# Normed mixer of bidirectional gated linear attention and gated short convolution

A Trainium2 kernel in Tile, and a series of changes to it. Each change is traced through the code, then its result is given.

The kernel normalises and transposes `x`, splits it and the weights into high and low F32R parts, and computes the input projections mostly as three matmuls per product; `pair` does most of them with seven block products over the blocks `hb` and `t1` to `t4`. Attention projections, gate sums and convolution results go to DRAM tiles, and the head loop then reads the first two back to run both attention directions, carrying states `s0` and `s1`. The output projection is a set of `out_part` generators, advanced by `more` in units of three matmuls and interleaved with the head loop. Tiles come from tagged pools with a fixed number of slots, and pools that are never open together share SBUF. The opening runs in the written order per engine (`tc.manual_schedule()`); elsewhere the scheduler reorders ready work under tracked dependences.

## The reference

~~~python
import jax, jax.numpy as jnp
from jax import lax
import numpy as np
D_MODEL = 1024
BATCH = 1
SEQ = 1024
DEPTH = 1
GLA_HEADS = 4
GLA_DK = 128
GLA_DV = 256
GLA_QK_W = GLA_HEADS * GLA_DK
GLA_V_W = GLA_HEADS * GLA_DV
GATE_RANK = 16
GATE_NORM = 16.0
CHUNK = 64
CONV_W = 1024
CONV_WIDTH = 3
MIX_W = GLA_V_W + CONV_W
SPLITS = [GLA_QK_W, GLA_QK_W, GLA_V_W, GLA_V_W, GATE_RANK, GATE_RANK,
          CONV_W, CONV_W, CONV_W, CONV_W]
IN_W = sum(SPLITS)
EPS = 1e-6
kernel_name = "hybrid_gla_shortconv_parallel_heads"
def rmsnorm(x, g):
    xf = x.astype(jnp.float32)
    y = xf * lax.rsqrt(jnp.mean(xf * xf, axis=-1, keepdims=True) + EPS)
    return (y * g.astype(jnp.float32)).astype(x.dtype)
def gla_direction(q, k, v, g, strict):
    bsz, nh, s, dk = q.shape
    dv = v.shape[-1]
    n = s // CHUNK
    q = q.reshape(bsz, nh, n, CHUNK, dk)
    k = k.reshape(bsz, nh, n, CHUNK, dk)
    v = v.reshape(bsz, nh, n, CHUNK, dv)
    g = g.reshape(bsz, nh, n, CHUNK, dk)
    b = jnp.cumsum(g, axis=3)
    b_ref = b[:, :, :, CHUNK // 2:CHUNK // 2 + 1, :]
    att = jnp.einsum('bhncd,bhnjd->bhncj', q * jnp.exp(b - b_ref), k * jnp.exp(b_ref - b))
    mask = jnp.tril(jnp.ones((CHUNK, CHUNK), dtype=bool), k=-1 if strict else 0)
    att = jnp.where(mask, att, 0.0)
    o_intra = jnp.einsum('bhncj,bhnjv->bhncv', att, v)
    b_last = b[:, :, :, -1:, :]
    q_in = q * jnp.exp(b)
    k_out = k * jnp.exp(b_last - b)
    decay_chunk = jnp.exp(b_last[:, :, :, 0, :])
    xs = (jnp.moveaxis(q_in, 2, 0), jnp.moveaxis(k_out, 2, 0),
          jnp.moveaxis(v, 2, 0), jnp.moveaxis(decay_chunk, 2, 0))
    def step(state, inp):
        qc, kc, vc, dc = inp
        o = jnp.einsum('bhcd,bhdv->bhcv', qc, state)
        state = dc[..., None] * state + jnp.einsum('bhcd,bhcv->bhdv', kc, vc)
        return state, o
    s0 = jnp.zeros((bsz, nh, dk, dv), jnp.float32)
    _, o_inter = lax.scan(step, s0, xs)
    o = o_intra + jnp.moveaxis(o_inter, 0, 2)
    return o.reshape(bsz, nh, s, dv)
def to_heads(t, d):
    bsz, s, _ = t.shape
    return t.reshape(bsz, s, -1, d).transpose(0, 2, 1, 3)
def hybrid_mixer(h, w_in, w_gk_f, b_gk_f, w_gk_b, b_gk_b, gla_norm_g, conv_w, conv_b, w_out):
    bsz, s, _ = h.shape
    proj = jnp.einsum('bsd,de->bse', h, w_in)
    idx = np.cumsum(SPLITS)[:-1].tolist()
    (q, k, v, z_a, lr_f, lr_b, b_gate, c_gate, h_c, z_c) = jnp.split(proj, idx, axis=-1)
    f32 = jnp.float32
    q = to_heads(q.astype(f32), GLA_DK) * (GLA_DK ** -0.5)
    k = to_heads(k.astype(f32), GLA_DK)
    v = to_heads(v.astype(f32), GLA_DV)
    g_f = jax.nn.log_sigmoid(jnp.einsum('bsr,re->bse', lr_f.astype(f32), w_gk_f.astype(f32))
                             + b_gk_f.astype(f32)) / GATE_NORM
    g_b = jax.nn.log_sigmoid(jnp.einsum('bsr,re->bse', lr_b.astype(f32), w_gk_b.astype(f32))
                             + b_gk_b.astype(f32)) / GATE_NORM
    g_f = to_heads(g_f, GLA_DK)
    g_b = to_heads(g_b, GLA_DK)
    o_fwd = gla_direction(q, k, v, g_f, strict=False)
    flip = lambda t: jnp.flip(t, axis=2)
    o_bwd = flip(gla_direction(flip(q), flip(k), flip(v), flip(g_b), strict=True))
    o = o_fwd + o_bwd
    o = o * lax.rsqrt(jnp.mean(o * o, axis=-1, keepdims=True) + EPS) * gla_norm_g.astype(f32)
    y_a = o.transpose(0, 2, 1, 3).reshape(bsz, s, GLA_V_W)
    y_a = (y_a * jax.nn.silu(z_a.astype(f32))).astype(h.dtype)
    u = c_gate * h_c
    up = jnp.pad(u, ((0, 0), (1, 1), (0, 0)))
    conv = (conv_w[0] * up[:, :-2] + conv_w[1] * up[:, 1:-1] + conv_w[2] * up[:, 2:]) + conv_b
    y_c = b_gate * conv * jax.nn.silu(z_c)
    y = jnp.concatenate([y_a, y_c.astype(h.dtype)], axis=-1)
    return jnp.einsum('bse,ed->bsd', y, w_out)
def setup_inputs(seed: int = 0) -> dict:
    key = jax.random.key(seed)
    ks = jax.random.split(key, 14)
    nrm = lambda k_, shp, sc: jax.random.normal(k_, shp, jnp.float32) * sc
    return {
        "x": nrm(ks[0], (BATCH, SEQ, D_MODEL), 1.0),
        "norm_g": 1.0 + nrm(ks[1], (DEPTH, D_MODEL), 0.02),
        "w_in": nrm(ks[2], (DEPTH, D_MODEL, IN_W), D_MODEL ** -0.5),
        "w_gk_f": nrm(ks[3], (DEPTH, GATE_RANK, GLA_QK_W), GATE_RANK ** -0.5),
        "b_gk_f": nrm(ks[4], (DEPTH, GLA_QK_W), 0.1),
        "w_gk_b": nrm(ks[5], (DEPTH, GATE_RANK, GLA_QK_W), GATE_RANK ** -0.5),
        "b_gk_b": nrm(ks[6], (DEPTH, GLA_QK_W), 0.1),
        "gla_norm_g": 1.0 + nrm(ks[7], (DEPTH, GLA_DV), 0.02),
        "conv_w": nrm(ks[8], (DEPTH, CONV_WIDTH, CONV_W), CONV_WIDTH ** -0.5),
        "conv_b": nrm(ks[9], (DEPTH, CONV_W), 0.02),
        "w_out": nrm(ks[10], (DEPTH, MIX_W, D_MODEL), MIX_W ** -0.5),
        "final_g": 1.0 + nrm(ks[11], (D_MODEL,), 0.02),
    }
def reference(x, norm_g, w_in, w_gk_f, b_gk_f, w_gk_b, b_gk_b, gla_norm_g, conv_w, conv_b, w_out, final_g):
    for layer in range(DEPTH):
        h = rmsnorm(x, norm_g[layer])
        x = x + hybrid_mixer(h, w_in[layer], w_gk_f[layer], b_gk_f[layer], w_gk_b[layer],
                             b_gk_b[layer], gla_norm_g[layer], conv_w[layer], conv_b[layer],
                             w_out[layer])
    return rmsnorm(x, final_g)
_drawn_inputs = setup_inputs
def setup_inputs(seed=0):
    import zlib
    import numpy as np
    out = dict(_drawn_inputs(seed))
    spreads = {}
    factors = {'b_gk_f': 5.01, 'b_gk_b': 4.845, 'gla_norm_g': 7.649, 'conv_b': 7.898, 'final_g': 2.83}
    for name, (base, spread) in spreads.items():
        noise = np.random.default_rng([zlib.crc32(name.encode()), seed]).standard_normal(out[name].shape)
        drawn = base * np.exp(spread * noise) if base else spread * noise
        out[name] = __import__('jax').numpy.asarray(drawn.astype(out[name].dtype))
    for name, factor in factors.items():
        out[name] = (out[name] * factor).astype(out[name].dtype)
    return out
~~~

## The kernel

This version passes the check below.

~~~python
from contextlib import ExitStack
import concourse.bass as bass
import concourse.tile as tile
from concourse import mybir
from concourse.masks import make_identity
from concourse._compat import with_exitstack
F32 = mybir.dt.float32
F32R = mybir.dt.float32r
I32 = mybir.dt.int32
BF16 = mybir.dt.bfloat16
AF = mybir.ActivationFunctionType
ALU = mybir.AluOpType
PSUM = bass.MemoryType.PSUM
DRAM = bass.MemoryType.DRAM
P = 128
S = 1024
D = 1024
NH = 4
DK = 128
DV = 256
RANK = 16
CH = 64
CW = 1024
EPS = 1e-6
GN = 16.0
NT = S // P
ND = D // P
Q0, K0, V0, Z0, L0 = 0, 512, 1024, 2048, 3072
CB0 = 3104
CC0, CX0, CZ0 = CB0 + CW, CB0 + 2 * CW, CB0 + 3 * CW
@with_exitstack
def tile_hybrid_gla_shortconv(ctx, tc, x, norm_g, w_in, w_gk_f, b_gk_f, w_gk_b, b_gk_b,
                              gla_norm_g, conv_w, conv_b, w_out, final_g, out):
    nc = tc.nc
    V, A, G, T = nc.vector, nc.scalar, nc.gpsimd, nc.tensor
    x = x[0]
    out = out[0]
    w_in = w_in[0].rearrange("(c p) e -> p c e", p=P)
    w_out = w_out[0].rearrange("(c p) e -> p c e", p=P)
    const = ctx.enter_context(tc.tile_pool(name="const", bufs=1))
    stat = ctx.enter_context(tc.tile_pool(name="stat", bufs=4))
    dram = ctx.enter_context(tc.tile_pool(name="dram", bufs=1, space=DRAM))
    front = ExitStack()
    hp = front.enter_context(tc.tile_pool(name="hp", bufs=1, reuse_waits="tile"))
    ws = ctx.enter_context(tc.tile_pool(name="ws", bufs=3, side="right", reuse_waits="tile"))
    pj = ctx.enter_context(tc.tile_pool(name="pj", bufs=2, space=PSUM, reuse_waits="tile"))
    pq = front.enter_context(tc.tile_pool(name="pq", bufs=2, space=PSUM, reuse_waits="tile"))
    b_dram = [[dram.tile([P, S], F32, name=f"b_dram{h}{d}") for d in range(2)] for h in range(NH)]
    q_dram = [dram.tile([P, S], F32, name=f"q_dram{h}") for h in range(NH)]
    k_dram = [dram.tile([P, S], F32, name=f"k_dram{h}") for h in range(NH)]
    v_dram = [dram.tile([P, NT, DV], F32, name=f"v_dram{h}") for h in range(NH)]
    z_dram = [dram.tile([P, 2, S], F32, name=f"z_dram{h}") for h in range(NH)]
    yc_dram = dram.tile([P, NT, S], F32, name="yc_dram")
    ya_dram = dram.tile([P, NH * 2, S], F32, name="ya_dram")
    first, vst = ExitStack(), ExitStack()
    vw = vst.enter_context(tc.tile_pool(name="vw", bufs=4, side="right", reuse_waits="tile"))
    xp = first.enter_context(tc.tile_pool(name="xp", bufs=1, reuse_waits="tile"))
    xts = []
    def load_x(t):
        xt = xp.tile([P, D], F32, name=f"xt{t}")
        nc.sync.dma_start(xt, x[t * P:(t + 1) * P, :])
        xts.append(xt)
    def weights(src):
        r = ws.tile([P, ND, P], F32, name="raw")
        r = r.rearrange("p c e -> p (c e)").rearrange("p (c e) -> p c e", e=src.shape[2])
        nc.sync.dma_start(r, src)
        return r
    def load_v(h, i):
        return weights(w_in[:, 4 * i:4 * i + 4, V0 + h * DV:V0 + (h + 1) * DV])
    g_row = xp.tile([1, D], F32, name="g_row")
    nc.sync.dma_start(g_row, norm_g)
    load_x(0)
    v_raw0 = [load_v(0, 0)]
    load_x(1)
    v_raw0.append(load_v(0, 1))
    for t in range(2, NT):
        load_x(t)
    lr_w = xp.tile([P, ND, 2 * RANK], F32, name="lr_w")
    nc.sync.dma_start(lr_w, w_in[:, :, L0:L0 + 2 * RANK])
    gk = xp.tile([P, NH * DK], F32, name="gk")
    for d, wg in enumerate((w_gk_f, w_gk_b)):
        for r in range(4):
            o = d * 64 + r * RANK
            nc.sync.dma_start(gk[o:o + RANK], wg[0])
    ident = const.tile([P, P], F32, name="ident")
    make_identity(nc, ident)
    ones = xp.tile([1, P], F32, name="ones")
    G.memset(ones, 1.0)
    mhalf = const.tile([P, 1], F32, name="mhalf")
    G.memset(mhalf, -0.5)
    smask = const.tile([P, 512], F32, name="smask")
    G.memset(smask, 1.0)
    G.memset(smask.rearrange("p (c t) -> p c t", t=CH)[:, :, 0:1], 0.0)
    mask_f = const.tile([P, P], F32, name="mask_f")
    mask_b = const.tile([P, P], F32, name="mask_b")
    G.memset(mask_f, 1.0)
    G.memset(mask_b, 1.0)
    G.affine_select(out=mask_f, in_=mask_f, pattern=[[1, P]], compare_op=ALU.is_ge,
                    fill=0.0, base=0, channel_multiplier=-1)
    G.affine_select(out=mask_b, in_=mask_b, pattern=[[-1, P]], compare_op=ALU.is_gt,
                    fill=0.0, base=0, channel_multiplier=1)
    G.memset(mask_f[0:CH, CH:P], 0.0)
    G.memset(mask_b[CH:P, 0:CH], 0.0)
    mask_f_i = mask_f.bitcast(I32)
    mask_b_i = mask_b.bitcast(I32)
    bgk = const.tile([P, 2, NH], F32, name="bgk")
    gng = const.tile([P, 2], F32, name="gng")
    cw = const.tile([P, 3, NT], F32, name="cw")
    cb = const.tile([P, NT], F32, name="cb")
    with nc.allow_non_contiguous_dma(reason="small vectors by partition"):
        nc.sync.dma_start(bgk[:, 0, :], b_gk_f[0].rearrange("(c p) -> p c", p=P))
        nc.sync.dma_start(bgk[:, 1, :], b_gk_b[0].rearrange("(c p) -> p c", p=P))
        nc.sync.dma_start(gng, gla_norm_g[0].rearrange("(c p) -> p c", p=P))
        nc.sync.dma_start(cb, conv_b[0].rearrange("(c p) -> p c", p=P))
        for t in range(3):
            nc.sync.dma_start(cw[:, t, :], conv_w[0, t].rearrange("(c p) -> p c", p=P))
    gng_h = const.tile([P, 2], F32, name="gng_h")
    V.tensor_scalar(gng_h, gng, 0.5 * DV ** 0.5, None, ALU.mult)
    def inv_rms(ss, eps_n):
        rs = stat.tile([P, 1], F32, name="rs", bufs=6)
        V.tensor_scalar(rs, ss, eps_n, None, ALU.add)
        G.tensor_tensor(rs, rs, mhalf, ALU.pow)
        return rs
    def split(hi, lo, src, e_hi=A, e_lo=G):
        (e_hi.copy if e_hi is A else e_hi.tensor_copy)(hi, src)
        e_lo.tensor_tensor(lo, src, hi.bitcast(F32), ALU.subtract)
    def block(pool, name):
        return tuple(pool.tile([P, 4, 512], F32R, name=f"{name}_{n}") for n in ("hi", "lo"))
    hb = [[block(hp, f"h{d}{s_}") for s_ in range(2)] for d in range(2)]
    lrw = xp.tile([P, ND, P], F32R, name="lrw")
    y_pair = lambda: (ws.tile([P, 4, P], F32R, name="y_hi"), ws.tile([P, 4, P], F32R, name="y_lo"))
    fl = lambda a: a.rearrange("p c t -> p (c t)")
    def bank():
        return pj.tile([P, 512], F32, name="out")
    def scale_of(t):
        sq = xp.tile([P, D], BF16, name="sq", bufs=2)
        ss = stat.tile([P, 1], F32, name="ss")
        A.activation(sq, xts[t], AF.Square, accum_out=ss)
        return inv_rms(ss, D * EPS)
    def scale_x(t, rs):
        for o in (0, 512):
            sl = slice(o, o + 512)
            V.scalar_tensor_tensor(xts[t][:, sl], xts[t][:, sl], rs, gb[:, sl], ALU.mult, ALU.mult)
    def turn_x(t):
        for d in range(2):
            ps = pq.tile([P, 512], F32, name=("pa", "pb", "pc")[(2 * t + d) % 3])
            for c in range(4):
                T.transpose(ps[:, c * P:(c + 1) * P], xts[t][:, (4 * d + c) * P:(4 * d + c + 1) * P], ident)
            hi, lo = (b[:, :, t % 4 * P:(t % 4 + 1) * P] for b in hb[d][t // 4])
            ps = ps.rearrange("p (c t) -> p c t", t=P)
            A.copy(hi, ps)
            V.tensor_tensor(lo, ps, hi.bitcast(F32), ALU.subtract)
    def h_tile(part, c, t):
        return hb[c // 4][t // 4][part][:, c % 4, t % 4 * P:(t % 4 + 1) * P]
    def split_v(raw, e_hi=A, e_lo=G):
        pr = tuple(vw.tile([P, 4, DV], F32R, name=f"v_{n}") for n in ("hi", "lo"))
        split(*pr, raw, e_hi, e_lo)
        return pr
    def mul_v(ps, t, wv, part):
        a, w_ = ((0, 0), (1, 0), (0, 1))[part]
        for c in range(ND):
            T.matmul(ps, h_tile(a, c, t), wv[c // 4][w_][:, c % 4, :], start=part == 0 and c == 0,
                     stop=part == 2 and c == ND - 1)
    def store_v(h, t, ps):
        n = ps.shape[1] // DV
        vt = fl(ws.tile([P, 4, P], F32, name="s", bufs=2))[:, 0:n * DV]
        A.copy(vt, ps)
        nc.sync.dma_start(v_dram[h][:, t:t + n, :], vt.rearrange("p (t e) -> p t e", e=DV))
    with tc.manual_schedule():
        gb = xp.tile([P, D], F32, name="gb")
        def spread_g(o):
            ps = bank()
            T.matmul(ps, ones, g_row[:, o:o + 512], start=True, stop=True)
            V.tensor_scalar(gb[:, o:o + 512], ps, D ** 0.5, None, ALU.mult)
        spread_g(0)
        rs = [scale_of(0)]
        spread_g(512)
        scale_x(0, rs[0])
        sq1 = scale_of(1)
        wv = [split_v(v_raw0[0], V)]
        turn_x(0)
        wv.append(split_v(v_raw0[1], V, V))
        scale_x(1, sq1)
        for t in range(NT):
            ps = bank()[:, 0:DV]
            mul_v(ps, t, wv, 0)
            if t + 2 < NT:
                rs = scale_of(t + 2)
            if t == 0:
                mul_v(ps, t, wv, 1)
            if t + 1 < NT:
                turn_x(t + 1)
            if t + 2 < NT:
                scale_x(t + 2, rs)
            if t > 0:
                mul_v(ps, t, wv, 1)
            mul_v(ps, t, wv, 2)
            store_v(0, t, ps)
        lrw6 = lrw.rearrange("p c (d r z k) -> p c d r z k", d=2, r=2, z=2)
        src = lr_w.rearrange("p c (d k) -> p c d k", d=2)
        for r in range(2):
            split(lrw6[:, :, :, r, 0], lrw6[:, :, :, r, 1], src, V, V)
    wv = [split_v(load_v(1, i)) for i in range(2)]
    gk_hi, gk_lo = (fl(a) for a in y_pair())
    split(gk_hi, gk_lo, gk, V, V)
    lr = [fl(a) for a in y_pair()]
    for half in range(2):
        lps = bank()
        for c in range(ND):
            for j in range(2):
                T.matmul(lps, lrw[:, c, :], hb[c // 4][half][j][:, c % 4, :],
                         start=c == 0 and j == 0, stop=c == ND - 1 and j == 1)
        A.copy(lr[half], lps)
        for o in (32, 96):
            V.tensor_tensor(lr[half][o:o + 32], lps[o:o + 32], lr[half][o:o + 32].bitcast(F32), ALU.subtract)
    first.close()
    tp = front.enter_context(tc.tile_pool(name="tp", bufs=1, reuse_waits="tile"))
    gt = vst.enter_context(tc.tile_pool(name="gt", bufs=5, reuse_waits="tile"))
    def values(h, wv):
        for t in (4, 6, 0, 2):
            ps = bank()
            for i in range(2):
                for part in range(3):
                    mul_v(ps[:, i * DV:(i + 1) * DV], t + i, wv, part)
            store_v(h, t, ps)
            yield
    t1, t2, t3 = (block(tp, f"t{i}") for i in (1, 2, 3))
    def f_tile():
        return gt.tile([P, 512], F32, name="f")
    def joined(blk, c):
        f = f_tile()
        V.tensor_tensor(f, blk[0].bitcast(F32)[:, c], blk[1].bitcast(F32)[:, c], ALU.add)
        return f
    def minus(a, b_, blk, c, f):
        V.tensor_tensor(f, a, b_, ALU.subtract)
        split(blk[0][:, c], blk[1][:, c], f)
    def sums():
        for c in range(4):
            f01, f00, f11 = (joined(hb[d][s_], c) for d, s_ in ((0, 1), (0, 0), (1, 1)))
            minus(f01, f00, t1, c, f00)
            minus(f11, f01, t3, c, f01)
            minus(f11, f00, t2, c, f11)
            yield
    beside = sums()
    for h in range(1, NH):
        w_next = [split_v(load_v(h + 1, i)) for i in range(2)] if h + 1 < NH else None
        for _ in values(h, wv):
            next(beside, None)
        wv = w_next
    t4 = block(hp, "h01")
    for c in range(4):
        f = joined(t2, c)
        minus(joined(hb[1][0], c), f, t4, c, f)
    vst.close()
    wk = front.enter_context(tc.tile_pool(name="wk", bufs=2, reuse_waits="tile"))
    b00, b11, b10 = hb[0][0], hb[1][1], hb[1][0]
    def part(src):
        hi = ws.tile([P, 4, P], F32R, name="a_hi", bufs=9)
        lo = ws.tile([P, 4, P], F32R, name="a_lo", bufs=9)
        split(hi, lo, src)
        return hi, lo
    def tmp():
        return wk.tile([P, 512], F32, name="tmp", bufs=9)
    def pair(col0, col1, take):
        raw = [weights(w_in[:, :, col:col + P]) for col in (col0, col1)]
        a00, a01, a10, a11 = raw[0][:, 0:4], raw[0][:, 4:8], raw[1][:, 0:4], raw[1][:, 4:8]
        def comb(x0, x1, op):
            f = ws.tile([P, 4, P], F32, name="s", bufs=2)
            V.tensor_tensor(f, x0, x1, op)
            return f
        o00 = part(a00)
        s1 = comb(a10, a11, ALU.add)
        s2 = comb(s1, a00, ALU.subtract)
        os2 = part(s2)
        os1 = part(s1)
        V.tensor_tensor(a10, a00, a10, ALU.subtract)
        os3 = part(a10)
        o01 = part(a01)
        o11 = part(a11)
        V.tensor_tensor(a01, a01, s2, ALU.subtract)
        os4 = part(a01)
        def product(ps, a, b_, start, stop):
            for k in range(4):
                for j, (x0, x1) in enumerate(((0, 0), (0, 1), (1, 0))):
                    T.matmul(ps, a[x0][:, k, :], b_[x1][:, k, :], start=start and k == 0 and j == 0,
                             stop=stop and k == 3 and j == 2, skip_group_check=not start)
        pa, pb, pc = (pq.tile([P, 512], F32, name=n) for n in ("pa", "pb", "pc"))
        product(pa, o00, b00, True, True)
        p1 = tmp()
        A.copy(p1, pa)
        product(pb, os2, t2, True, True)
        V.tensor_tensor(p1, pb, p1, ALU.add)
        product(pc, os1, t1, True, True)
        u = tmp()
        V.tensor_tensor(u, pc, p1, ALU.add)
        product(pa, o01, b10, False, True)
        take(0, 0, pa)
        product(pb, os3, t3, True, True)
        c11 = tmp()
        V.tensor_tensor(c11, pb, u, ALU.add)
        take(1, 1, c11)
        product(pc, os4, b11, True, True)
        V.tensor_tensor(u, pc, u, ALU.add)
        take(0, 1, u)
        product(pb, o11, t4, False, True)
        V.tensor_tensor(p1, pb, p1, ALU.add)
        take(1, 0, p1)
    def to_dram(dsts):
        def take(e, half, ap):
            sl = slice(half * 512, half * 512 + 512)
            if (e, half) == (0, 0):
                t_ = tmp()
                A.copy(t_, ap)
                ap = t_
            nc.sync.dma_start(dsts[e][:, sl], ap)
        return take
    def silu2_to_dram(dst):
        def take(e, half, ap):
            th = tmp()
            A.activation(th, ap, AF.Tanh, scale=0.5)
            V.scalar_tensor_tensor(th, th, 1.0, ap, ALU.add, ALU.mult)
            nc.sync.dma_start(dst[:, e, half * 512:half * 512 + 512], th)
        return take
    def gates(h, d):
        bias = bgk[:, d, h:h + 1]
        dr = slice(d * 64, d * 64 + 64)
        b = wk.tile([P, S + 2], F32, name="u", bufs=3)[:, 0:S]
        ms = []
        for half in range(2):
            ps = bank()
            for i, w in enumerate((gk_hi, gk_lo)):
                T.matmul(ps, w[dr, h * DK:(h + 1) * DK], lr[half][dr], start=i == 0, stop=i == 1)
            m = tmp()
            A.activation(b[:, half * 512:half * 512 + 512], ps, AF.Abs, bias=bias)
            V.tensor_scalar(m, ps, bias, 0.0, ALU.add, ALU.min)
            ms.append(m)
        A.activation(b, b, AF.Exp, scale=-1.0)
        A.activation(b, b, AF.Ln, bias=1.0)
        for half, m in enumerate(ms):
            b_ = b[:, half * 512:half * 512 + 512]
            V.tensor_tensor(m, m, b_, ALU.subtract)
            if d == 0:
                V.tensor_tensor_scan(b_, smask, m, 0.0, ALU.mult, ALU.add)
            else:
                V.tensor_tensor_scan(b_[:, ::-1], smask, m[:, ::-1], 0.0, ALU.mult, ALU.add)
        nc.sync.dma_start(b_dram[h][d], b)
    def conv_u(j):
        u = wk.tile([P, S + 2], F32, name="u", bufs=3)
        G.memset(u[:, 0:1], 0.0)
        G.memset(u[:, S + 1:S + 2], 0.0)
        kept = {}
        def take(e, half, ap):
            o = half * 512
            if (e, half) == (0, 0):
                t_ = tmp()
                A.copy(t_, ap)
                ap = t_
            kept[e, half] = ap
            if (1 - e, half) in kept:
                G.tensor_tensor(u[:, 1 + o:513 + o], kept[0, half], kept[1, half], ALU.mult)
        pair(CC0 + j * P, CX0 + j * P, take)
        return u
    def conv_y(j, u):
        ys = []
        for o in (0, 512):
            y = tmp()
            A.activation(y, u[:, 1 + o:513 + o], AF.Identity, bias=cb[:, j:j + 1], scale=cw[:, 1, j:j + 1])
            V.scalar_tensor_tensor(y, u[:, o:512 + o], cw[:, 0, j:j + 1], y, ALU.mult, ALU.add)
            V.scalar_tensor_tensor(y, u[:, 2 + o:514 + o], cw[:, 2, j:j + 1], y, ALU.mult, ALU.add)
            ys.append(y)
        seen = []
        def take(e, half, ap):
            y = ys[half]
            if e == 0:
                th = wk.tile([P, 512], F32, name="th")
                A.activation(th, ap, AF.Tanh, scale=0.5)
                V.scalar_tensor_tensor(th, th, 1.0, ap, ALU.add, ALU.mult)
                V.scalar_tensor_tensor(y, th, 0.5, y, ALU.mult, ALU.mult)
            else:
                G.tensor_tensor(y, ap, y, ALU.mult)
            seen.append(half)
            if seen.count(half) == 2:
                nc.sync.dma_start(yc_dram[:, j, half * 512:half * 512 + 512], y)
        pair(CZ0 + j * P, CB0 + j * P, take)
    for j in range(CW // P):
        conv_y(j, conv_u(j))
        gates(j // 2, j % 2)
    for h in range(NH):
        pair(Q0 + h * DK, K0 + h * DK, to_dram((q_dram[h], k_dram[h])))
        pair(Z0 + h * DV, Z0 + h * DV + P, silu2_to_dram(z_dram[h]))
    front.close()
    resp = ctx.enter_context(tc.tile_pool(name="resp", bufs=1, reuse_waits="tile"))
    gl = ExitStack()
    st = gl.enter_context(tc.tile_pool(name="st", bufs=2, reuse_waits="tile"))
    dq = gl.enter_context(tc.tile_pool(name="dq", bufs=2, reuse_waits="tile"))
    hd = gl.enter_context(tc.tile_pool(name="hd", bufs=2, reuse_waits="tile"))
    hx = gl.enter_context(tc.tile_pool(name="hx", bufs=2, reuse_waits="tile"))
    pg = gl.enter_context(tc.tile_pool(name="pg", bufs=1, space=PSUM, reuse_waits="tile"))
    GS = 2
    SH = (1, 1, 1, 1, 1), (2, 2, 2, 2, 2)
    res = [resp.tile([P, D], F32, name=f"res{t}") for t in range(NT)]
    fg = resp.tile([P, D], F32, name="fg")
    def out_part(row0, turn, last=False):
        wc = []
        for j in range(4):
            raw = weights(w_out[:, row0 + j, :].rearrange("p (c e) -> p c e", e=P))
            wc.append([part(raw[:, 4 * dh:4 * dh + 4]) for dh in range(2)])
        for t in range(NT):
            y = turn(t)
            while y is None:
                yield False
                y = turn(t)
            yh, yl = y
            if row0 == NT:
                xr = fl(weights(x[t * P:(t + 1) * P, :].rearrange("p (c e) -> p c e", e=P)))
            for dh in range(2):
                cs = slice(dh * 512, dh * 512 + 512)
                ps = bank()
                for j in range(4):
                    wh, wl = (fl(w) for w in wc[j][dh])
                    for i, (a, w) in enumerate(((yh, wh), (yh, wl), (yl, wh))):
                        T.matmul(ps, a[:, j, :], w, start=j == 0 and i == 0, stop=j == 3 and i == 2)
                    if j == 3:
                        V.tensor_tensor(res[t][:, cs], ps, (xr if row0 == NT else res[t])[:, cs], ALU.add)
                        if last:
                            finish(t, dh)
                    yield True
    def stored(y_dram, n0):
        def turn(t):
            raw = ws.tile([P, 4, P], F32, name="s", bufs=2)
            nc.sync.dma_start(raw, y_dram[:, n0:n0 + 4, t * P:(t + 1) * P])
            y = y_pair()
            split(*y, raw)
            return y
        return turn
    fss = {}
    def finish(t, dh):
        r = res[t][:, dh * 512:dh * 512 + 512]
        f = fg[:, dh * 512:dh * 512 + 512]
        sq = resp.tile([P, 512], BF16, name="fsq")
        ss = fss[t, dh] = stat.tile([P, 1], F32, name="fss", bufs=6)
        A.activation(sq, r, AF.Square, accum_out=ss)
        if dh == 0:
            V.tensor_tensor(r, r, f, ALU.mult)
            V.tensor_scalar(ss, ss, D * EPS, None, ALU.add)
            return
        rs = inv_rms(ss, fss[t, 0])
        r0 = res[t][:, 0:512]
        A.activation(r0, r0, AF.Copy, scale=rs)
        nc.sync.dma_start(out[t * P:(t + 1) * P, 0:512], r0)
        V.scalar_tensor_tensor(r, r, rs, f, ALU.mult, ALU.mult)
        nc.sync.dma_start(out[t * P:(t + 1) * P, 512:D], r)
    def load_head(h):
        r = {}
        r["b5"] = []
        for d in (1, 0):
            b = hd.tile([P, S], F32, name=f"b{d}")
            nc.sync.dma_start(b, b_dram[h][d])
            r["b5"].insert(0, b.rearrange("p (r c t) -> p r c t", c=2, t=CH))
            if d == 1:
                k = hd.tile([P, S], F32, name="k")
                nc.sync.dma_start(k, k_dram[h])
                v = hd.tile([P, NT, DV], F32, name="v")
                nc.sync.dma_start(v, v_dram[h])
        q = hx.tile([P, S], F32, name="q")
        nc.sync.dma_start(q, q_dram[h])
        r["q"], r["k"] = (a.rearrange("p (r c t) -> p r c t", c=2, t=CH) for a in (q, k))
        r["v"] = v
        r["sz"] = []
        return r
    def load_z(h, r):
        for half in range(2):
            z = hx.tile([P, 2, 512], F32, name="z", bufs=3)
            nc.sync.dma_start(z, z_dram[h][:, :, half * 512:half * 512 + 512])
            r["sz"].append(z)
    def decays(r):
        r["dc"], r["dp"] = [], []
        for d in range(2):
            dc = st.tile([P, NT, 2], F32, name=f"dc{d}")
            A.activation(dc, r["b5"][d][:, :, :, (CH - 1) * (1 - d)], AF.Exp, scale=1.0 / GN)
            dp = st.tile([P, NT], F32, name=f"dp{d}")
            V.tensor_tensor(dp, dc[:, :, 0], dc[:, :, 1], ALU.mult)
            r["dc"].append(dc)
            r["dp"].append(dp)
        r["kx"] = hx.tile([P, NT, 2, CH], F32, name="kx")
        r["sb"] = [None] * NT
    def start_head(h):
        r = load_head(h)
        decays(r)
        return r
    def to_last(r, d, rs, last):
        b = r["b5"][d]
        e = dq.tile([P, GS, 2, CH], F32, name="e")
        V.tensor_tensor(e, b[:, rs], b[:, rs, :, last:last + 1].to_broadcast([P, GS, 2, CH]), ALU.subtract)
        A.activation(e, e, AF.Exp, scale=-1.0 / GN)
        return e
    def prep_b(r, r0):
        rs = slice(r0, r0 + GS)
        e = to_last(r, 1, rs, 0)
        kx, k4 = r["kx"], r["k"][:, rs]
        ko = dq.tile([P, GS, 2, CH], F32, name="ko1")
        V.tensor_tensor(kx[:, rs, 1], k4[:, :, 1], e[:, :, 1], ALU.mult)
        V.tensor_tensor(ko[:, :, 0], k4[:, :, 0], e[:, :, 0], ALU.mult)
        V.tensor_tensor(ko[:, :, 1], kx[:, rs, 1], r["dc"][1][:, rs, 0:1].to_broadcast([P, GS, CH]), ALU.mult)
        return ko
    def prep_f(r, r0, g):
        rs = slice(r0, r0 + GS)
        q4, k4, kx, dc = r["q"][:, rs], r["k"][:, rs], r["kx"], r["dc"]
        g.update(qt=[], kt=[], qs=[])
        qx = dq.tile([P, GS, 2, CH], F32, name="qx")
        for d, ref in ((0, CH // 2), (1, CH - 1 - CH // 2)):
            b = r["b5"][d]
            dd = dq.tile([P, GS, 2, CH], F32, name="dd", bufs=1)
            V.tensor_tensor(dd, b[:, rs], b[:, rs, :, ref:ref + 1].to_broadcast([P, GS, 2, CH]), ALU.subtract)
            qq = dq.tile([P, GS, 2, CH], F32, name=f"qt{d}")
            kk = dq.tile([P, GS, 2, CH], F32, name=f"kt{d}")
            A.activation(qq, dd, AF.Exp, scale=1.0 / GN)
            A.activation(kk, dd, AF.Exp, scale=-1.0 / GN)
            yield
            G.tensor_tensor(qq, qq, q4, ALU.mult)
            G.tensor_tensor(kk, kk, k4, ALU.mult)
            e = dq.tile([P, GS, 2, CH], F32, name="e")
            A.activation(e, b[:, rs], AF.Exp, scale=1.0 / GN)
            yield
            near, far = (0, 1) if d == 0 else (1, 0)
            ss = dq.tile([P, GS, 2, CH], F32, name=f"qs{d}")
            V.tensor_tensor(ss[:, :, near], q4[:, :, near], e[:, :, near], ALU.mult)
            V.tensor_tensor(qx[:, :, far], q4[:, :, far], e[:, :, far], ALU.mult)
            V.tensor_tensor(ss[:, :, far], qx[:, :, far],
                            dc[d][:, rs, near:near + 1].to_broadcast([P, GS, CH]), ALU.mult)
            g["qt"].append(qq)
            g["kt"].append(kk)
            g["qs"].append(ss)
            yield
        e = to_last(r, 0, rs, CH - 1)
        yield
        ko = dq.tile([P, GS, 2, CH], F32, name="ko0")
        V.tensor_tensor(kx[:, rs, 0], k4[:, :, 0], e[:, :, 0], ALU.mult)
        V.tensor_tensor(ko[:, :, 1], k4[:, :, 1], e[:, :, 1], ALU.mult)
        V.tensor_tensor(ko[:, :, 0], kx[:, rs, 0], dc[0][:, rs, 1:2].to_broadcast([P, GS, CH]), ALU.mult)
        g.update(qx=qx, ko=ko)
        yield
    def scores(r, g, t):
        i = t % GS
        pa = pg.tile([P, 3, P], F32, name="pa", bufs=2)
        T.matmul(pa[:, 0], fl(r["kx"][:, t]), fl(g["qx"][:, i]), start=True, stop=True)
        T.matmul(pa[:, 1], fl(g["kt"][0][:, i]), fl(g["qt"][0][:, i]), start=True, stop=True)
        T.matmul(pa[:, 2], fl(g["kt"][1][:, i]), fl(g["qt"][1][:, i]), start=True, stop=True)
        at = dq.tile([P, P], F32, name="at")
        V.tensor_copy(at, pa[:, 0])
        V.copy_predicated(at, mask_f_i, pa[:, 1])
        V.copy_predicated(at, mask_b_i, pa[:, 2])
        return at
    def output(r, g, t, at, s_f):
        i = t % GS
        o = pg.tile([P, DV], F32, name="po")
        mm = []
        if r["sb"][t] is not None:
            mm.append((fl(g["qs"][1][:, i]), r["sb"][t]))
        if s_f is not None:
            mm.append((fl(g["qs"][0][:, i]), s_f))
        mm.append((at, r["v"][:, t]))
        for j, (l, m) in enumerate(mm):
            T.matmul(o, l, m, start=j == 0, stop=j == len(mm) - 1)
        sq = dq.tile([P, DV], BF16, name="osq", bufs=1)
        ss = stat.tile([P, 1], F32, name="oss")
        A.activation(sq, o, AF.Square, accum_out=ss)
        on = dq.tile([P, DV], F32, name="on")
        A.activation(on, o, AF.Copy, scale=inv_rms(ss, DV * EPS * DK))
        return on
    def store(h, r, py, t, on):
        i = t % GS
        if i == 0:
            py[0] = pg.tile([P, 2, GS * P], F32, name="py")
        for e2 in range(2):
            T.transpose(py[0][:, e2, i * P:(i + 1) * P], on[:, e2 * P:(e2 + 1) * P], ident)
        if i == GS - 1:
            r0 = t + 1 - GS
            yt = dq.tile([P, 2, GS * P], F32, name="yt")
            for e2 in range(2):
                o4 = r0 % 4 * P
                V.scalar_tensor_tensor(yt[:, e2], py[0][:, e2], gng_h[:, e2:e2 + 1],
                                       r["sz"][r0 // 4][:, e2, o4:o4 + GS * P], ALU.mult, ALU.mult)
            if h < NH - 1:
                nc.sync.dma_start(ya_dram[:, h * 2:h * 2 + 2, r0 * P:(r0 + GS) * P], yt)
                return
            for j in range(GS):
                raw = ws.tile([P, 4, P], F32, name="s", bufs=2)
                nc.sync.dma_start(raw[:, 0:2], ya_dram[:, 2 * h - 2:2 * h, (r0 + j) * P:(r0 + j + 1) * P])
                y = y_last[r0 + j] = y_pair()
                for k, src in ((0, raw[:, 0:2]), (2, yt[:, :, j * P:(j + 1) * P])):
                    split(y[0][:, k:k + 2], y[1][:, k:k + 2], src)
    def turns(items):
        pk = pg.tile([P, 2, P], F32, name="pk")
        ks = dq.tile([P, 2, P], F32, name="ks")
        for r, t, d, kt in items:
            T.transpose(pk[:, d], kt, ident)
            A.copy(ks[:, d], pk[:, d])
        return ks
    def states(items, ks, s_f):
        pu = pg.tile([P, 2, DV], F32, name="pu")
        for r, t, d, kt in items:
            T.matmul(pu[:, d], ks[:, d], r["v"][:, t], start=True, stop=True)
        for r, t, d, kt in items:
            s = st.tile([P, DV], F32, name=f"s{d}", bufs=(2, NT + 1)[d])
            old = s_f if d == 0 else r["sb"][t]
            if old is None:
                V.tensor_copy(s, pu[:, d])
            else:
                V.scalar_tensor_tensor(s, old, r["dp"][d][:, t:t + 1], pu[:, d], ALU.mult, ALU.add)
            if d == 0:
                s_f = s
            else:
                r["sb"][t - 1] = s
        return s_f
    y_last = {}
    parts = [out_part(NT, stored(yc_dram, 0)), out_part(NT + 4, stored(yc_dram, 4)),
             out_part(0, stored(ya_dram, 0)), out_part(4, y_last.get, True)]
    def more(n=1):
        while n > 0 and parts:
            done = next(parts[0], None)
            if done is None:
                parts.pop(0)
            elif done:
                n -= 1
            else:
                return
    more(8)
    nc.sync.dma_start(fg, final_g.partition_broadcast(P))
    V.tensor_scalar(fg, fg, D ** 0.5, None, ALU.mult)
    heads = [start_head(0)]
    ko1 = {}
    for t in range(NT - 1, 0, -1):
        if t % GS == GS - 1:
            ko1[0, t // GS] = prep_b(heads[0], t + 1 - GS)
        items = [(heads[0], t, 1, fl(ko1[0, t // GS][:, t % GS]))]
        ks = turns(items)
        more(3)
        states(items, ks, None)
        more(3)
        if t == 4:
            load_z(0, heads[0])
    gs = {(0, 0): {}}
    for _ in prep_f(heads[0], 0, gs[0, 0]):
        pass
    at = {(0, 0): scores(heads[0], gs[0, 0], 0)}
    heads.append(start_head(1))
    ons = []
    py = [None]
    ahead = iter(())
    for h in range(NH):
        r = heads[h]
        nxt = heads[h + 1] if h + 1 < NH else None
        s_f = None
        if nxt is not None:
            load_z(h + 1, nxt)
        for t in range(NT):
            n = h * NT + t
            if t % GS == 0:
                for _ in ahead:
                    pass
                m = n // GS + 1
                if m < NH * NT // GS:
                    hh, gg = divmod(m, NT // GS)
                    gs[hh, gg] = {}
                    ahead = prep_f(heads[hh], gg * GS, gs[hh, gg])
                if nxt is not None:
                    tb = NT - 1 - t
                    ko1[h + 1, tb // GS] = prep_b(nxt, tb + 1 - GS)
            share = list(SH[0] if nxt is not None else SH[1])
            def step(k=2):
                more(share.pop(0))
                for _ in range(k):
                    next(ahead, None)
            g = gs[h, t // GS]
            on = output(r, g, t, at[h, t], s_f)
            step()
            items = []
            if t < NT - 1:
                items.append((r, t, 0, fl(g["ko"][:, t % GS])))
            tb = NT - 1 - t
            if nxt is not None and tb > 0:
                items.append((nxt, tb, 1, fl(ko1[h + 1, tb // GS][:, tb % GS])))
            ks = turns(items) if items else None
            if ons:
                store(*ons.pop())
            step()
            step(0)
            if items:
                s_f = states(items, ks, s_f)
            step(0 if t % 2 == 0 else 4)
            ons.append((h, r, py, t, on))
            if n + 1 < NH * NT:
                hh, tt = divmod(n + 1, NT)
                if t % GS == GS - 1:
                    for _ in ahead:
                        pass
                at[hh, tt] = scores(heads[hh], gs[hh, tt // GS], tt)
            step(0)
        if h + 2 < NH:
            heads.append(start_head(h + 2))
    store(*ons.pop())
    more(NT * NT)
    gl.close()
_INS = ["x", "norm_g", "w_in", "w_gk_f", "b_gk_f", "w_gk_b", "b_gk_b", "gla_norm_g",
        "conv_w", "conv_b", "w_out", "final_g"]
def kernel(**inputs):
    import numpy as _np
    import concourse.bacc as _bacc
    from concourse.bass_utils import run_bass_kernel_spmd as _run
    nc = _bacc.Bacc("TRN2", target_bir_lowering=False, num_devices=1, dynamic_dma_scratch_size=1024)
    arrays, args = {}, []
    for name in _INS:
        a = _np.ascontiguousarray(inputs[name])
        arrays[f"in_{name}"] = a
        args.append(nc.dram_tensor(f"in_{name}", a.shape, mybir.dt.from_np(a.dtype), kind="ExternalInput").ap())
    args.append(nc.dram_tensor("out_0", inputs["x"].shape, F32, kind="ExternalOutput").ap())
    with tile.TileContext(nc, schedule_with_timeline_sim=True) as tc:
        tile_hybrid_gla_shortconv(tc, *args)
    r = _run(nc, [arrays], core_ids=[0])
    return r.results[0]["out_0"]
~~~

## The check

Each version is built for the chip and then run in the instruction-level simulator with its race detector on. The run must end, and the outputs must be finite and agree with the reference within bounds. A version can fail by a data race (a PSUM bank conflict among them), a semaphore race, a deadlock, NaN or inf, wrong values, a read of memory that it has not written, or a refusal by the build. The simulator fills memory that was never written with NaN and refuses most reads of bytes that still belong to an earlier tile. Tile gives a tile its slot at its first write; tiles of one tag take their slots in the order in which the code first writes them, while other ready work may be reordered; a deadlock over slots is found when the kernel is built.

## Change 1, to the kernel above

~~~diff
--- before.py
+++ after.py
@@ -163,7 +163,7 @@
                      stop=part == 2 and c == ND - 1)
     def store_v(h, t, ps):
         n = ps.shape[1] // DV
-        vt = fl(ws.tile([P, 4, P], F32, name="s", bufs=2))[:, 0:n * DV]
+        vt = fl(ws.tile([P, 4, P], F32, name="s", bufs=3))[:, 0:n * DV]
         A.copy(vt, ps)
         nc.sync.dma_start(v_dram[h][:, t:t + n, :], vt.rearrange("p (t e) -> p t e", e=DV))
     with tc.manual_schedule():
@@ -215,7 +215,7 @@
             V.tensor_tensor(lr[half][o:o + 32], lps[o:o + 32], lr[half][o:o + 32].bitcast(F32), ALU.subtract)
     first.close()
     tp = front.enter_context(tc.tile_pool(name="tp", bufs=1, reuse_waits="tile"))
-    gt = vst.enter_context(tc.tile_pool(name="gt", bufs=5, reuse_waits="tile"))
+    gt = vst.enter_context(tc.tile_pool(name="gt", bufs=4, reuse_waits="tile"))
     def values(h, wv):
         for t in (4, 6, 0, 2):
             ps = bank()
@@ -260,25 +260,25 @@
         split(hi, lo, src)
         return hi, lo
     def tmp():
-        return wk.tile([P, 512], F32, name="tmp", bufs=9)
+        return wk.tile([P, 512], F32, name="tmp", bufs=11)
     def pair(col0, col1, take):
         raw = [weights(w_in[:, :, col:col + P]) for col in (col0, col1)]
         a00, a01, a10, a11 = raw[0][:, 0:4], raw[0][:, 4:8], raw[1][:, 0:4], raw[1][:, 4:8]
-        def comb(x0, x1, op):
-            f = ws.tile([P, 4, P], F32, name="s", bufs=2)
+        def comb(f, x0, x1, op):
+            f = f.rearrange("p (c e) -> p c e", e=P)
             V.tensor_tensor(f, x0, x1, op)
             return f
+        def s_tile():
+            return fl(ws.tile([P, 4, P], F32, name="s", bufs=3))
         o00 = part(a00)
-        s1 = comb(a10, a11, ALU.add)
-        s2 = comb(s1, a00, ALU.subtract)
+        s1 = comb(s_tile(), a10, a11, ALU.add)
+        s2 = comb(s_tile(), s1, a00, ALU.subtract)
         os2 = part(s2)
         os1 = part(s1)
-        V.tensor_tensor(a10, a00, a10, ALU.subtract)
-        os3 = part(a10)
         o01 = part(a01)
+        os3 = part(comb(tmp(), a00, a10, ALU.subtract))
+        os4 = part(comb(tmp(), a01, s2, ALU.subtract))
         o11 = part(a11)
-        V.tensor_tensor(a01, a01, s2, ALU.subtract)
-        os4 = part(a01)
         def product(ps, a, b_, start, stop):
             for k in range(4):
                 for j, (x0, x1) in enumerate(((0, 0), (0, 1), (1, 0))):
@@ -427,7 +427,7 @@
                     yield True
     def stored(y_dram, n0):
         def turn(t):
-            raw = ws.tile([P, 4, P], F32, name="s", bufs=2)
+            raw = ws.tile([P, 4, P], F32, name="s", bufs=3)
             nc.sync.dma_start(raw, y_dram[:, n0:n0 + 4, t * P:(t + 1) * P])
             y = y_pair()
             split(*y, raw)
@@ -585,7 +585,7 @@
                 nc.sync.dma_start(ya_dram[:, h * 2:h * 2 + 2, r0 * P:(r0 + GS) * P], yt)
                 return
             for j in range(GS):
-                raw = ws.tile([P, 4, P], F32, name="s", bufs=2)
+                raw = ws.tile([P, 4, P], F32, name="s", bufs=3)
                 nc.sync.dma_start(raw[:, 0:2], ya_dram[:, 2 * h - 2:2 * h, (r0 + j) * P:(r0 + j + 1) * P])
                 y = y_last[r0 + j] = y_pair()
                 for k, src in ((0, raw[:, 0:2]), (2, yt[:, :, j * P:(j + 1) * P])):
~~~

The change gives tag `s` three slots and `tmp` eleven, cuts `gt` to four, and has `pair` compute the `os3` and `os4` operands in `tmp` tiles instead of in place in `raw`. Two things are to be checked: whether `s1` and `s2` keep their contents until every `comb` and `part` reading them has run, and whether the pools open together fit in SBUF in each phase.

`s1` is written by `comb(s_tile(), a10, a11, ALU.add)` and `s2` by the next `comb`, in two `s` slots. `s1` is read by that second `comb` and by `part(s1)`; `s2` is read by `part(s2)` and by `comb(tmp(), a01, s2, ALU.subtract)`. All four readers stand in the same `pair` call, which asks for no third `s` tile. A slot returns only after all accessors of its tile, so a later call cannot overwrite either one, and no reader needs a third `s` slot. All four requests for `s` say `bufs=3`. A `pair` call and the tiles held across it take at most nine `tmp` tiles, of eleven. `sums` holds three `f` tiles at once, and the `t4` loop waits only for work traced before it or a `split` of its own, so four `gt` slots suffice.

Per partition `const` and `stat` take 4.375 KiB, `hp` 64 and `ws` 66. With `xp` 51.5 and `vw` 32 that is 217.875. With `tp` 48, `vw` 32 and `gt` 8 it is 222.375. With `tp` and `wk` 38.1 it is 220.5. In the last phase `ws`, `const`, `stat` and 146.875 for `resp` to `hx` give 217.25. The Trainium skill (SBUF) gives 224 KiB, less the scratch of `dynamic_dma_scratch_size=1024`; the kernel above passes at the same 222.375, with `ws` 64 and `gt` 10, and no phase takes more, so each fits.

Verdict: it passes the check.

Result: the version passed the check.

## Change 2, on top of change 1

~~~diff
--- before.py
+++ after.py
@@ -163,24 +163,27 @@
                      stop=part == 2 and c == ND - 1)
     def store_v(h, t, ps):
         n = ps.shape[1] // DV
-        vt = fl(ws.tile([P, 4, P], F32, name="s", bufs=3))[:, 0:n * DV]
+        vt = fl(ws.tile([P, 4, P], F32, name="s", bufs=2))[:, 0:n * DV]
         A.copy(vt, ps)
         nc.sync.dma_start(v_dram[h][:, t:t + n, :], vt.rearrange("p (t e) -> p t e", e=DV))
     with tc.manual_schedule():
         gb = xp.tile([P, D], F32, name="gb")
-        def spread_g(o):
+        def spread_g(o, scaled):
             ps = bank()
             T.matmul(ps, ones, g_row[:, o:o + 512], start=True, stop=True)
-            V.tensor_scalar(gb[:, o:o + 512], ps, D ** 0.5, None, ALU.mult)
-        spread_g(0)
-        rs = [scale_of(0)]
-        spread_g(512)
-        scale_x(0, rs[0])
-        sq1 = scale_of(1)
-        wv = [split_v(v_raw0[0], V)]
+            scaled(gb[:, o:o + 512], ps)
+        spread_g(0, lambda dst, src: V.tensor_scalar(dst, src, D ** 0.5, None, ALU.mult))
+        rs0 = scale_of(0)
+        spread_g(512, lambda dst, src: A.activation(dst, src, AF.Copy, scale=D ** 0.5))
+        scale_x(0, rs0)
+        rs1 = scale_of(1)
+        wv = [tuple(vw.tile([P, 4, DV], F32R, name=f"v_{n}") for n in ("hi", "lo")) for _ in range(2)]
+        for i in range(2):
+            V.tensor_copy(wv[i][0], v_raw0[i])
+        G.tensor_tensor(wv[0][1], v_raw0[0], wv[0][0].bitcast(F32), ALU.subtract)
         turn_x(0)
-        wv.append(split_v(v_raw0[1], V, V))
-        scale_x(1, sq1)
+        scale_x(1, rs1)
+        V.tensor_tensor(wv[1][1], v_raw0[1], wv[1][0].bitcast(F32), ALU.subtract)
         for t in range(NT):
             ps = bank()[:, 0:DV]
             mul_v(ps, t, wv, 0)
@@ -254,10 +257,10 @@
     vst.close()
     wk = front.enter_context(tc.tile_pool(name="wk", bufs=2, reuse_waits="tile"))
     b00, b11, b10 = hb[0][0], hb[1][1], hb[1][0]
-    def part(src):
+    def part(src, e_lo=G):
         hi = ws.tile([P, 4, P], F32R, name="a_hi", bufs=9)
         lo = ws.tile([P, 4, P], F32R, name="a_lo", bufs=9)
-        split(hi, lo, src)
+        split(hi, lo, src, A, e_lo)
         return hi, lo
     def tmp():
         return wk.tile([P, 512], F32, name="tmp", bufs=11)
@@ -397,7 +400,7 @@
     hx = gl.enter_context(tc.tile_pool(name="hx", bufs=2, reuse_waits="tile"))
     pg = gl.enter_context(tc.tile_pool(name="pg", bufs=1, space=PSUM, reuse_waits="tile"))
     GS = 2
-    SH = (1, 1, 1, 1, 1), (2, 2, 2, 2, 2)
+    SH = (0, 1, 1, 1, 1), (2, 2, 2, 2, 2)
     res = [resp.tile([P, D], F32, name=f"res{t}") for t in range(NT)]
     fg = resp.tile([P, D], F32, name="fg")
     def out_part(row0, turn, last=False):
@@ -430,7 +433,7 @@
             raw = ws.tile([P, 4, P], F32, name="s", bufs=3)
             nc.sync.dma_start(raw, y_dram[:, n0:n0 + 4, t * P:(t + 1) * P])
             y = y_pair()
-            split(*y, raw)
+            split(*y, raw, A, V)
             return y
         return turn
     fss = {}
@@ -517,7 +520,7 @@
             A.activation(qq, dd, AF.Exp, scale=1.0 / GN)
             A.activation(kk, dd, AF.Exp, scale=-1.0 / GN)
             yield
-            G.tensor_tensor(qq, qq, q4, ALU.mult)
+            V.tensor_tensor(qq, qq, q4, ALU.mult)
             G.tensor_tensor(kk, kk, k4, ALU.mult)
             e = dq.tile([P, GS, 2, CH], F32, name="e")
             A.activation(e, b[:, rs], AF.Exp, scale=1.0 / GN)
@@ -715,7 +718,7 @@
         arrays[f"in_{name}"] = a
         args.append(nc.dram_tensor(f"in_{name}", a.shape, mybir.dt.from_np(a.dtype), kind="ExternalInput").ap())
     args.append(nc.dram_tensor("out_0", inputs["x"].shape, F32, kind="ExternalOutput").ap())
-    with tile.TileContext(nc, schedule_with_timeline_sim=True) as tc:
+    with tile.TileContext(nc) as tc:
         tile_hybrid_gla_shortconv(tc, *args)
     r = _run(nc, [arrays], core_ids=[0])
     return r.results[0]["out_0"]
~~~

The change gives `store_v`'s `s` tile two slots, reorders the opening splits, moves some elementwise work between engines, lowers the first `SH` share and drops the timeline-sim flag. Two things are to be checked: whether every request for tag `s` agrees with the slot count its pool holds, and whether `y_pair` tiles kept in `y_last` can be released before later ones need their slots.

Tag `s` of pool `ws` is requested in four places: `store_v`, `s_tile` in `pair`, `turn` in `stored`, and `store`. One tag of one pool is one set of slots, and every request must name the same `bufs`. The first request traced is `store_v(0, t, ps)` at `t = 0` of the manual schedule, with `bufs=2`; 19 more `store_v` calls repeat it. Then `conv_y(j, conv_u(j))` runs at `j = 0`, `conv_u` calls `pair`, and `s1 = comb(s_tile(), a10, a11, ALU.add)` asks for the same tag with `bufs=3`. Two and three disagree, and the request is rejected while the kernel is being traced. The requests in `stored` and `store` also say three and clash in the same way, but they are traced later.

The `y_last` pairs are read by the matmuls of the fourth `out_part`, and the question of their slots is not reached. Tracing stops at the first `pair`, ahead of every `y_last` entry, and the kernel is never built.

Verdict: the build refuses it.

Result: the version was refused by the build.

~~~text
AssertionError: In a pool, same tags must have the same bufs, align_bytes and offset, but bufs 3 != 2 or align_bytes 32 != 32 or offset None != None for s
  line 389, in tile_hybrid_gla_shortconv: conv_y(j, conv_u(j))
  line 364, in conv_u: pair(CC0 + j * P, CX0 + j * P, take)
  line 277, in pair: s1 = comb(s_tile(), a10, a11, ALU.add)
  line 275, in s_tile: return fl(ws.tile([P, 4, P], F32, name="s", bufs=3))
~~~

## Change 3, on top of change 1

~~~diff
--- before.py
+++ after.py
@@ -254,10 +254,10 @@
     vst.close()
     wk = front.enter_context(tc.tile_pool(name="wk", bufs=2, reuse_waits="tile"))
     b00, b11, b10 = hb[0][0], hb[1][1], hb[1][0]
-    def part(src):
+    def part(src, e_lo=G):
         hi = ws.tile([P, 4, P], F32R, name="a_hi", bufs=9)
         lo = ws.tile([P, 4, P], F32R, name="a_lo", bufs=9)
-        split(hi, lo, src)
+        split(hi, lo, src, A, e_lo)
         return hi, lo
     def tmp():
         return wk.tile([P, 512], F32, name="tmp", bufs=11)
@@ -397,14 +397,14 @@
     hx = gl.enter_context(tc.tile_pool(name="hx", bufs=2, reuse_waits="tile"))
     pg = gl.enter_context(tc.tile_pool(name="pg", bufs=1, space=PSUM, reuse_waits="tile"))
     GS = 2
-    SH = (1, 1, 1, 1, 1), (2, 2, 2, 2, 2)
+    SH = (0, 1, 1, 1, 1), (2, 2, 2, 2, 2)
     res = [resp.tile([P, D], F32, name=f"res{t}") for t in range(NT)]
     fg = resp.tile([P, D], F32, name="fg")
     def out_part(row0, turn, last=False):
         wc = []
         for j in range(4):
             raw = weights(w_out[:, row0 + j, :].rearrange("p (c e) -> p c e", e=P))
-            wc.append([part(raw[:, 4 * dh:4 * dh + 4]) for dh in range(2)])
+            wc.append([part(raw[:, 4 * dh:4 * dh + 4], V) for dh in range(2)])
         for t in range(NT):
             y = turn(t)
             while y is None:
@@ -430,7 +430,7 @@
             raw = ws.tile([P, 4, P], F32, name="s", bufs=3)
             nc.sync.dma_start(raw, y_dram[:, n0:n0 + 4, t * P:(t + 1) * P])
             y = y_pair()
-            split(*y, raw)
+            split(*y, raw, A, V)
             return y
         return turn
     fss = {}
@@ -517,7 +517,7 @@
             A.activation(qq, dd, AF.Exp, scale=1.0 / GN)
             A.activation(kk, dd, AF.Exp, scale=-1.0 / GN)
             yield
-            G.tensor_tensor(qq, qq, q4, ALU.mult)
+            V.tensor_tensor(qq, qq, q4, ALU.mult)
             G.tensor_tensor(kk, kk, k4, ALU.mult)
             e = dq.tile([P, GS, 2, CH], F32, name="e")
             A.activation(e, b[:, rs], AF.Exp, scale=1.0 / GN)
@@ -715,7 +715,7 @@
         arrays[f"in_{name}"] = a
         args.append(nc.dram_tensor(f"in_{name}", a.shape, mybir.dt.from_np(a.dtype), kind="ExternalInput").ap())
     args.append(nc.dram_tensor("out_0", inputs["x"].shape, F32, kind="ExternalOutput").ap())
-    with tile.TileContext(nc, schedule_with_timeline_sim=True) as tc:
+    with tile.TileContext(nc) as tc:
         tile_hybrid_gla_shortconv(tc, *args)
     r = _run(nc, [arrays], core_ids=[0])
     return r.results[0]["out_0"]
~~~

The change moves several subtractions and one multiply from GpSimd to the Vector engine, lowers the first `SH` share to zero and drops the timeline-sim flag. Two things are to be checked: whether `y_pair` slots suffice when `stored` tiles and `y_last` tiles interleave at the new pace, and whether `more` still traces each `ya_dram` read after the `store` that writes it.

`y_hi` and `y_lo` have three slots each. `more` takes 8 + 7 × 6 = 50 units before the head loop, and each `out_part` has 8 × 2 × 4 = 64. `SH[0]` sums to 4, so head 3 starts at unit 146 and takes ten per `t`. At its `t = 2`, after 168 units, `store` makes `y_last[0]` and `y_last[1]`; `stored` tiles 5, 6 and 7 then pass through the third slot. At `t = 4`, after 188 units, `y_last[2]` and `y_last[3]` want slots. Tile 7 is freed by units 189 to 192 and `y_last[0]` by 193 to 200. Those matmuls need no new `y_pair`, so they run ahead, and no circle closes. Later pairs follow the same chain.

`stored(ya_dram, 0)` is first called at unit 129. Nineteen turns reach 50 + 76 = 126, so this falls in head 2, `t = 3`. The last `store` of head 1 is traced at head 2, `t = 0`. Head 2's last `store` is traced at head 3, `t = 0`, ahead of the `store` reads that begin at `t = 2`. Every read follows its write and depends on it, whichever order the scheduler picks.

Verdict: it passes the check.

Result: the version passed the check.

## Change 4, on top of change 1

~~~diff
--- before.py
+++ after.py
@@ -215,7 +215,7 @@
             V.tensor_tensor(lr[half][o:o + 32], lps[o:o + 32], lr[half][o:o + 32].bitcast(F32), ALU.subtract)
     first.close()
     tp = front.enter_context(tc.tile_pool(name="tp", bufs=1, reuse_waits="tile"))
-    gt = vst.enter_context(tc.tile_pool(name="gt", bufs=4, reuse_waits="tile"))
+    gt = vst.enter_context(tc.tile_pool(name="gt", bufs=5, reuse_waits="tile"))
     def values(h, wv):
         for t in (4, 6, 0, 2):
             ps = bank()
~~~

The change raises the `gt` pool from four slots of tag `f` to five. Two things are to be checked: whether `gt` fits in SBUF beside `hp`, `tp`, `vw` and the `ws` pool with three `s` slots, and whether the space `gt` takes from the closed `xp` pool is written only after the last accesses to `xp`'s tiles.

At `gt`, six SBUF pools are open. `hp` holds eight tiles of 8 KiB per partition, 64 KiB. `tp` holds three blocks of two such tiles, 48 KiB. `vw` has four slots each of `v_hi` and `v_lo` at 4 KiB, 32 KiB. `ws` has three `raw` slots of 4 KiB (12), three each of `y_hi` and `y_lo` (12), nine each of `a_hi` and `a_lo` (36) and three `s` slots of 2 KiB (6), together 66 KiB. `const` adds 3.75 KiB, and `stat` adds twenty slots padded to 32 bytes, 0.625 KiB. The sum is 214.375 KiB.

The Trainium skill (SBUF) gives 224 KiB per partition, which leaves 9.625 KiB before any DMA scratch is taken out; `dynamic_dma_scratch_size=1024` takes some of that as well. Five `f` slots of 2 KiB need 10 KiB.

The handover from `xp` is in order: `gt` is entered after `first.close()`, and a tile's space is released only after all its accessors. The fault is the size alone: no address range for `gt` exists, so the pool cannot be placed.

Verdict: the build refuses it.

Result: the version was refused by the build.

~~~text
ValueError: Not enough space for pool "gt" with 10 kb per partition, max_allocated=0 in MemoryType.SB. There was 8.46875 kb per partition left
  Pool allocated at kernel.py:218
  line 719, in kernel: tile_hybrid_gla_shortconv(tc, *args)
~~~

## Change 5, on top of change 3

~~~diff
--- before.py
+++ after.py
@@ -168,19 +168,22 @@
         nc.sync.dma_start(v_dram[h][:, t:t + n, :], vt.rearrange("p (t e) -> p t e", e=DV))
     with tc.manual_schedule():
         gb = xp.tile([P, D], F32, name="gb")
-        def spread_g(o):
+        def spread_g(o, scaled):
             ps = bank()
             T.matmul(ps, ones, g_row[:, o:o + 512], start=True, stop=True)
-            V.tensor_scalar(gb[:, o:o + 512], ps, D ** 0.5, None, ALU.mult)
-        spread_g(0)
-        rs = [scale_of(0)]
-        spread_g(512)
-        scale_x(0, rs[0])
-        sq1 = scale_of(1)
-        wv = [split_v(v_raw0[0], V)]
+            scaled(gb[:, o:o + 512], ps)
+        spread_g(0, lambda dst, src: V.tensor_scalar(dst, src, D ** 0.5, None, ALU.mult))
+        rs0 = scale_of(0)
+        spread_g(512, lambda dst, src: A.activation(dst, src, AF.Copy, scale=D ** 0.5))
+        scale_x(0, rs0)
+        rs1 = scale_of(1)
+        wv = [tuple(vw.tile([P, 4, DV], F32R, name=f"v_{n}") for n in ("hi", "lo")) for _ in range(2)]
+        for i in range(2):
+            V.tensor_copy(wv[i][0], v_raw0[i])
+        G.tensor_tensor(wv[0][1], v_raw0[0], wv[0][0].bitcast(F32), ALU.subtract)
         turn_x(0)
-        wv.append(split_v(v_raw0[1], V, V))
-        scale_x(1, sq1)
+        scale_x(1, rs1)
+        V.tensor_tensor(wv[1][1], v_raw0[1], wv[1][0].bitcast(F32), ALU.subtract)
         for t in range(NT):
             ps = bank()[:, 0:DV]
             mul_v(ps, t, wv, 0)
~~~

The change reorders the opening of the manual schedule, scales the second half of `gb` on the Scalar engine, and issues the first two `wv` splits as separate copies and subtractions. Two things are to be checked: whether the fixed engine order lets every instruction's inputs be produced without a circular wait, and whether both halves of each `wv` pair are written before `mul_v` reads them.

The written order is a single list, and each engine takes its own items from it. The Tensor engine has the two `ones` matmuls, then `turn_x(0)`. The Scalar engine has `Square` of `xts[0]`, the `Copy` into `gb[:, 512:1024]`, `Square` of `xts[1]`, then the `turn_x(0)` copies. The Vector engine has the first `gb` half, the `inv_rms` add for `rs0`, `scale_x(0, rs0)`, the add for `rs1`, both `tensor_copy` calls, the `turn_x(0)` low parts, `scale_x(1, rs1)` and the last subtraction. GpSimd has two `pow` calls and one subtraction. Every input is made earlier in the list. The two `spread_g` tiles fill both `out` banks, and the third `out` tile waits only for their two scalings, which are earlier too. The earliest unfinished item is always at the head of its queue, so no circle forms.

`mul_v` parts 0 and 1 read `wv[i][0]`, written by the two `tensor_copy` calls. Part 2 reads `wv[0][1]`, written on GpSimd, and `wv[1][1]`, written on the Vector engine. All four writes precede `for t in range(NT)` and are tracked dependences, so each half is complete when read.

Verdict: it passes the check.

Result: the version passed the check.

## Change 6, on top of change 1

~~~diff
--- before.py
+++ after.py
@@ -260,7 +260,7 @@
         split(hi, lo, src)
         return hi, lo
     def tmp():
-        return wk.tile([P, 512], F32, name="tmp", bufs=11)
+        return wk.tile([P, 512], F32, name="tmp", bufs=9)
     def pair(col0, col1, take):
         raw = [weights(w_in[:, :, col:col + P]) for col in (col0, col1)]
         a00, a01, a10, a11 = raw[0][:, 0:4], raw[0][:, 4:8], raw[1][:, 0:4], raw[1][:, 4:8]
~~~

The change lowers the slot count of tag `tmp` from eleven to nine. Two things are to be checked: whether the two `comb` operands, `p1`, `u`, `c11` and the tiles made by `take` can obtain slots in code order without a circular wait, and whether the `ys` tiles that `conv_y` holds across `pair` leave enough slots for that call.

`pair` asks for `tmp` in a fixed order: the operand of `os3`, the operand of `os4`, `p1`, `u`, then `c11`, with the tiles of `take` coming after `u`. That is five, plus one `t_` in `conv_u` or `to_dram`, or four `th` tiles in `silu2_to_dram`: six, six and nine. Each of these tiles has its last access inside its own call: a `part`, a multiply in `take`, or a DMA. None of those accesses needs a `tmp` tile from a later call. Nine slots cover the largest call even before it returns a single slot, and the earlier calls' tiles drain by themselves. `gates` asks for two and calls no `pair`.

`conv_y` creates two `ys` tiles before its `pair`, after `conv_u(j)` has been traced in full. Its `take` uses tag `th`, so the call adds only the five of `pair`, seven in all. The `ys` tiles are released by the DMA into `yc_dram` at the end of `take`, and two of the nine slots remain beyond the seven.

Verdict: it passes the check.

Result: the version passed the check.

## Change 7, to the kernel above

~~~diff
--- before.py
+++ after.py
@@ -215,7 +215,7 @@
             V.tensor_tensor(lr[half][o:o + 32], lps[o:o + 32], lr[half][o:o + 32].bitcast(F32), ALU.subtract)
     first.close()
     tp = front.enter_context(tc.tile_pool(name="tp", bufs=1, reuse_waits="tile"))
-    gt = vst.enter_context(tc.tile_pool(name="gt", bufs=5, reuse_waits="tile"))
+    gt = vst.enter_context(tc.tile_pool(name="gt", bufs=4, reuse_waits="tile"))
     def values(h, wv):
         for t in (4, 6, 0, 2):
             ps = bank()
~~~

The change lowers the `gt` pool from five slots of tag `f` to four. Two things are to be checked: whether `sums`, which holds `f01`, `f00` and `f11` together, can always obtain its next `f` slot, and whether the loop filling `t4` can hold both of its `joined` tiles while `t4` waits for the earlier `h01` tiles to be released.

In `sums` each `c` makes three `f` tiles. The first `minus` overwrites `f00`, the second overwrites `f01`, and the third reads `f00` and overwrites `f11`; each `split` then copies into `t1`, `t3` or `t2`. All these accesses are traced before the `yield`, and none asks for another `f`. With four slots the next `c` takes the fourth at once, and its second and third tiles wait for accesses that proceed without them. The three held together always fit.

The last loop takes two `f` tiles per `c`: `f` and the one from `joined(hb[1][0], c)`. The second is released after the subtraction; `f` stays until its `split` into `t4`. The first write of `t4` waits for the earlier `h01` tiles. Their readers are the `turn_x` subtractions, the `mul_v` and `lr` matmuls and the `joined` calls of `sums`. The subtractions and matmuls use no `f` tile, and the `sums` tiles come earlier in the tag's order. Three waiting `f` tiles leave one slot, the fourth `f` can take it, and the last `joined` waits only for a `split` that these readers let through.

Verdict: it passes the check.

Result: the version passed the check.
